# A change to a kernel

A Trainium2 kernel in raw Bass. Each change is traced through the code before it is run; then its result is given, and at the end why.

## The inputs

From the reference program:

~~~python
D_MODEL = 1024
BATCH = 1
SEQ = 1024
DEPTH = 1
DEC_BATCH = 8
DEC_SEQ = 8
PAST_LEN = 8192
PAGE_SIZE = 128
D_MIX = D_MODEL
RG_WIDTH = D_MIX // 2
RG_HEADS = 8
RG_HEAD_DIM = RG_WIDTH // RG_HEADS
CONV_WIDTH = 4
RG_C = 8.0
GLA_WIDTH = D_MIX - RG_WIDTH
GLA_HEADS = 4
GLA_DV = GLA_WIDTH // GLA_HEADS
GLA_DK = GLA_DV // 2
GLA_KEY_WIDTH = GLA_HEADS * GLA_DK
GLA_GATE_RANK = 16
GLA_GATE_NORMALIZER = 16.0
GLA_CHUNK = 32
D_FF = 2816
N_MEM = 256
XA_HEADS = 4
XA_HEAD_DIM = D_MODEL // XA_HEADS
EPS = 1e-6
OFF_RG_X = 0
OFF_RG_Y = OFF_RG_X + RG_WIDTH
OFF_Q = OFF_RG_Y + RG_WIDTH
OFF_K = OFF_Q + GLA_KEY_WIDTH
OFF_V = OFF_K + GLA_KEY_WIDTH
OFF_G = OFF_V + GLA_WIDTH
OFF_A = OFF_G + GLA_WIDTH
D_IN = OFF_A + GLA_GATE_RANK
kernel_name = "hymba_rglru_gla_macaron_memxattn_step"
~~~

The reference program's inputs, by name, type and shape:

~~~text
x_prompt: float32 [1, 1024, 1024]
x_sample: float32 [8, 8, 1024]
cache_mem_k: float32 [8, 256, 4, 256]
cache_mem_v: float32 [8, 256, 4, 256]
state_conv: float32 [8, 3, 512]
state_rglru: float32 [8, 512]
state_gla: float32 [8, 4, 64, 128]
mem_prompt: float32 [1, 256, 1024]
ffn1_norm: float32 [1024]
ffn1_w_gate: float32 [1024, 2816]
ffn1_w_up: float32 [1024, 2816]
ffn1_w_down: float32 [2816, 1024]
mix_norm: float32 [1024]
w_in: float32 [1024, 2576]
conv_w: float32 [4, 512]
conv_b: float32 [512]
rg_w_a: float32 [8, 64, 64]
rg_b_a: float32 [8, 64]
rg_w_x: float32 [8, 64, 64]
rg_b_x: float32 [8, 64]
rg_lambda: float32 [512]
rg_out_norm: float32 [512]
gla_w_a2: float32 [16, 256]
gla_b_a2: float32 [256]
gla_out_norm: float32 [128]
w_out: float32 [1024, 1024]
xattn_norm: float32 [1024]
mem_norm: float32 [1024]
w_cq: float32 [1024, 1024]
w_ck: float32 [1024, 1024]
w_cv: float32 [1024, 1024]
w_co: float32 [1024, 1024]
ffn2_norm: float32 [1024]
ffn2_w_gate: float32 [1024, 2816]
ffn2_w_up: float32 [1024, 2816]
ffn2_w_down: float32 [2816, 1024]
final_norm: float32 [1024]
~~~

## The kernel

This version passes the check below. Parts that the changes do not touch are left out, as marked.

~~~python
from contextlib import ExitStack
import concourse.bass as bass
from concourse import mybir
P = 128
D = 1024
KT = D // P
FF = 2816
FT = FF // P
SEQ, NSEQ, TS = 1024, 8, 8
SAMPLE = NSEQ * TS
TOK = SEQ + SAMPLE
MEM = 256
HEADS = 4
# ... lines 14 to 17 left out
NS = [384, 384, 320]
NMAX = 384
# ... lines 20 to 30 left out
V_EPS = 87
NV = 88
# ... lines 33 to 35 left out
ITS = FT // 2
FFN_TILES = 6 * ITS
STAGE_TILES = {"rg": (0, 8), "gla": (8, 12), "out": (20, 8), "memk": (28, 8), "memv": (36, 8), "cq": (44, 8), "co": (52, 8)}
STAGES = [("rg", 0), ("gla", 0), ("rg", 1), ("out", 0), ("gla", 1), ("rg", 2), ("out", 1), ("gla", 2),
          ("memk", 0), ("memv", 0), ("out", 2), ("cq", 0), ("co", 0), ("cq", 1), ("co", 1), ("cq", 2), ("co", 2)]
FIRST = {}
# ... lines 42 to 50 left out
def ffn_step(first, s):
    return (s % 2, s // 2) if first else (s // 3, s % 3)
class Norm:
    def __init__(self, kind, n, groups, rows, N, outs):
        self.kind, self.n, self.groups, self.rows, self.N, self.outs = kind, n, groups, rows, N, outs
        self.T = (N + P - 1) // P
GATES = [0, 4, 1, 5, 2, 6, 3, 7]
NORMS = {}
# ... lines 59 to 72 left out
    before = list(NORMS.values())
    a.quads = a.groups * a.rows // 4
    a.sq0 = sum(b.quads for b in before)
    a.sum0 = sum(b.quads for b in before if b.rows > 1)
    a.out0 = sum(b.outs for b in before)
    NORMS[kind, n] = a
for _k in [("ffn1", 0), ("ffn1", 1), ("ffn1", 2), ("mix", 0), ("mix", 1), ("rgo", 0), ("glo", 0), ("mix", 2), ("rgo", 1),
           ("glo", 1), ("mem", 0), ("rgo", 2), ("glo", 2), ("xan", 0), ("xan", 1), ("xan", 2),
           ("ffn2", 0), ("ffn2", 1), ("ffn2", 2), ("fin", 0), ("fin", 1), ("fin", 2)]:
    _norm(*_k)
TURN = {}
_used, _filled = [0] * 8, [0] * 8
_next = {0: 0, 4: 0}
def _turn(*key, full=True):
    ring = 0 if key[0] == "sc" or key[1] in ("ffn1", "ffn2") else 4
    if key[:3] in (("st", "ffn2", 0), ("rb", "ffn2", 0)):
        ring = 4
    b = ring + _next[ring] % 4
    _next[ring] += 1
    TURN[key] = (b, _used[b], _filled[b])
    _used[b] += 1
    _filled[b] += full
def _spread_turns(kind, n):
    for g in range(NORMS[kind, n].groups):
        _turn("rb", kind, n, g)
def _norm_turns(kind, n):
    _turn("st", kind, n, full=False)
# ... lines 100 to 183 left out
_turn("ot", 2, 3)
_spread_turns("ffn2", 0)
_norm_turns("ffn2", 1)
_norm_turns("ffn2", 2)
for _n in range(3):
    _norm_turns("fin", _n)
def program(nc, a, out):
    base = (nc.sbuf_base + 63) // 64 * 64
    end = nc.sbuf_usable_end
    ctx = ExitStack()
    with ctx:
        def at(name, shape, offset, dtype=F32):
            offset = (offset + 31) // 32 * 32
            size = 4
            for s in shape[1:]:
                size *= s
            assert offset + size <= end, (name, offset + size - end)
            return nc.alloc_sbuf_tensor_at(name, shape, dtype, offset=offset), offset + size
        x, o = at("x", [P, KT, TOK], base)
        sq, o = at("sq", [P, 4, NMAX], o)
        cst, o = at("cst", [P, NC_A], o)
        vec, o = at("vec", [P, NV], o)
        rgc, o = at("rgc", [P, 8, 4], o)
        st, o = at("st", [P, 2, 2, 12], o)
        sel, o = at("sel", [P, 8], o)
        o = (o + 63) // 64 * 64
        w_sb, ffn_end = at("w_sb", [P, 2, 6, 1024], o, F32R)
        w_raw, _ = at("w_raw", [P, 2, 6, 1024], o)
        w_hi_sb, w_lo_sb, raw = w_sb[:, 0], w_sb[:, 1], w_raw[:, 1]
# ... lines 213 to 223 stand in the diff
            a_lo[n], o = at(f"a_lo{n}", [P, KT, NS[n]], o, F32R)
        h_hi, h_lo = [None] * 2, [None] * 2
        frow, _ = at("frow", [P, 4, TOK], o)
        for i in range(2):
            h_hi[i], o = at(f"h_hi{i}", [P, TOK], o, F32R)
            h_lo[i], o = at(f"h_lo{i}", [P, TOK], o, F32R)
        sil, o = at("sil", [P, 2, NMAX], o)
        sq_b, _ = at("sq_b", [P, 4, NMAX], o - 4 * 2 * NMAX)
# ... lines 232 to 236 left out
        S, _ = at("S", [P, 8, 2, P], hole_hi)
        pt0, _ = at("pt0", [P, 2 * HEADS, P], hole_hi + slot)
        cmix, q = at("cmix", [P, NCONST - NC_A], hole_lo)
        pt1, _ = at("pt1", [P, 2 * HEADS, P], q)
# ... lines 241 to 243 left out
        pr, _ = at("pr", [P, 2, HEADS, MEM], hole_raw)
# ... lines 245 to 263 left out
        B, _ = at("B", [P, 2, NMAX], o)
        I, _ = at("I", [P, 4, NMAX], o + 4 * 4 * NMAX)
# ... lines 266 to 268 left out
        E_, _ = at("E_", [P, 2, NMAX], q)
        T_, _ = at("T_", [P, 4, NMAX], o + 4 * 4 * NMAX)
        osb, _ = at("osb", [P, 4, NMAX], o + 4 * 4 * NMAX)
        qa, _ = at("qa", [P, KT, NMAX], o)
# ... lines 273 to 278 left out
        s0, _ = at("s0", [P, NSEQ, 2, P], o2)
# ... lines 280 to 282 left out
        al, _ = at("al", [P, NMAX], o)
# ... lines 284 to 306 left out
        ps = ctx.enter_context(nc.psum_tensor("ps", [P, 8, 512], F32))
        ones, ident = cst[:, C_ONES:C_ONES + P], cst[:, C_ID:C_ID + P]
        def mixc(c0, n):
            return cmix[:, c0 - NC_A:c0 - NC_A + n]
        def sem(name):
            return ctx.enter_context(nc.semaphore(name))
        raw_in = [sem(f"raw_in{k}") for k in range(6)]
        x_in = [sem(f"x_in{n}") for n in range(3)]
        const_in, mix_in, mem_in, state_in, s0_in = [sem(k) for k in ("const_in", "mix_in", "mem_in", "state_in", "s0_in")]
        kc_in = [sem(f"kc_in{k}") for k in range(6)]
        stored, states_stored, y_stored = sem("stored"), sem("states_stored"), sem("y_stored")
        w_hi, w_lo = sem("w_hi"), sem("w_lo")
        stage_in, stage_out = [sem(f"stage_in{k}") for k in range(3)], [sem(f"stage_out{k}") for k in range(3)]
        stage_hi, stage_lo = sem("stage_hi"), sem("stage_lo")
        gu_done, silu_done, h_done, hhi_done, hid_done = [sem(k) for k in ("gu_done", "silu_done", "h_done", "hhi_done", "hid_done")]
        down_done, x_added = sem("down_done"), sem("x_added")
        tile_done, evicted = sem("tile_done"), sem("evicted")
        squared, summed, sq_used = sem("squared"), sem("summed"), sem("sq_used")
# ... lines 325 to 330 stand in the diff
        bank_free = [sem(f"bank_free{b}") for b in range(8)]
        dve_chain, act_chain = sem("dve_chain"), sem("act_chain")
        lam_done, pads_done = sem("lam_done"), sem("pads_done")
        taps_in, taps_out = sem("taps_in"), sem("taps_out")
        conv_done, mult_ready, rg_out = sem("conv_done"), sem("mult_ready"), sem("rg_out")
        decay_done, root_mult, y_done = sem("decay_done"), sem("root_mult"), sem("y_done")
        soft_done, eneg_done, edb_done, silug_done = [sem(k) for k in ("soft_done", "eneg_done", "edb_done", "silug_done")]
        b_out, db_out = sem("b_out"), sem("db_out")
        max_done, pr_done, ohi_done = sem("max_done"), sem("pr_done"), sem("ohi_done")
        maxs_done, ss_done, sv_done = sem("maxs_done"), sem("ss_done"), sem("sv_done")
        block = ctx.enter_context(nc.Block())
        def bank(*key):
            return ps[:, TURN[key][0], :]
        def fill_wait(eng, *key):
            b, used, _ = TURN[key]
            if used:
                eng.wait_ge(bank_free[b], used)
        def full_wait(eng, *key):
            b, _, filled = TURN[key]
# ... lines 350 to 354 left out
        def read_wait(eng, *key):
            b, used, _ = TURN[key]
            eng.wait_ge(bank_free[b], used + 1)
        def tokens(n):
            return slice(OFFS[n], OFFS[n] + NS[n])
# ... lines 360 to 366 left out
        GATE_UP_STEPS = 6 * ITS
        DOWNS = 3 * KT * ITS
        def wait_source(eng, kind, n):
            if kind == "ffn1":
                eng.wait_ge(x_in[n], 16)
            elif kind == "mix":
                eng.wait_ge(x_added, DOWNS - 3 * KT + KT * (n + 1))
            elif kind == "rgo":
                eng.wait_ge(rg_out, n + 1)
            elif kind == "glo":
                for t in range(TT):
                    for e in range(2):
                        read_wait(eng, "o", n, t, e)
# ... lines 380 to 385 left out
            elif kind == "fin":
                eng.wait_ge(x_added, 2 * DOWNS - 3 * KT + KT * (n + 1))
        def sample_rows(dst, b):
            c = NPROMPT[2] + TS * b
            return dst[:, :, c:c + TS].rearrange("p (h c) t -> p h c t", c=2)
        def sample_cols(q, b):
# ... lines 392 to 400 stand in the diff
            return frow[:, 2 * i % 4:2 * i % 4 + 2, TOK - NS[n]:TOK]
        def pair_halves(kind, n, i):
            hi, lo = (xh[n], xl[n]) if kind == "mix" else (a_hi[n], a_lo[n])
            return hi[:, 2 * i:2 * i + 2, 0:NS[n]], lo[:, 2 * i:2 * i + 2, 0:NS[n]]
        def rows_apart(kind, n):
            return kind in ("ffn1", "fin") or kind == "ffn2" and n > 0
        @block.sync
        def _(sp):
            def load_x_half(h, done):
                sp.dma_start(x[:, 4 * h:4 * h + 4, tokens(0)], a["x"].rearrange("(k p) t -> p k t", p=P)[:, 4 * h:4 * h + 4, tokens(0)])\
                  .then_inc(done, 16)
            def load_x(n):
                sp.dma_start(x[:, :, tokens(n)], a["x"].rearrange("(k p) t -> p k t", p=P)[:, :, tokens(n)]).then_inc(x_in[n], 16)
# ... lines 414 to 428 left out
            def ffn_loads(f):
                G, X = f * GATE_UP_STEPS, f * DOWNS
# ... lines 431 to 477 left out
            for t in range(MIX_TILES):
# ... lines 479 to 491 left out
                row = STAGE_TILES[stage[0]][0] + t - FIRST[stage]
# ... lines 493 to 534 left out
        def _(pool):
# ... lines 536 to 560 left out
            halves = [0]
            def norm_sum(kind, n, q, done):
                p = NORMS[kind, n]
                buf = squares(kind, n, q)
                halves[0] += 1
                pool.wait_ge(squared, p.sq0 + q + 1)
                nc.gpsimd.tensor_tensor(buf[:, 0:2, 0:p.N], buf[:, 0:2, 0:p.N], buf[:, 2:4, 0:p.N], ALU.add).then_inc(pool_half, 1)
                pool.wait_ge(pool_half, halves[0])
                nc.gpsimd.tensor_tensor(buf[:, 0, 0:p.N], buf[:, 0, 0:p.N], buf[:, 1, 0:p.N], ALU.add).then_inc(done, 1)
# ... lines 570 to 581 left out
            norm_sum("mem", 0, 1, summed)
            norm_sum("rgo", 2, 0, summed)
            for n in range(3):
                norm_sum("xan", n, 0, summed)
                norm_sum("xan", n, 1, summed)
# ... lines 587 to 595 stand in the diff
            def link(ins):
                chain[0] += 1
                ins.then_inc(act_chain, 1)
                act.wait_ge(act_chain, chain[0])
            def prep(slot_, uses):
                act.wait_ge(raw_in[slot_], 16 * uses)
                nc.scalar.activation(w_hi_sb[:, slot_, :], raw[:, slot_, :], ACT.Copy).then_inc(w_hi, 1)
            mix_uses = MIX_TILES // RING
            def ffn_prep(f, it, k):
                before = f * (ITS + (mix_uses if k < RING else 0))
                prep(k, before + it + 1)
            def stage_prep(it, j):
                act.wait_ge(stage_in[j % 3], 16 * (2 * it + j // 3 + 1))
                nc.scalar.activation(st_w[:, j % 3, 0, :], st_raw[:, j % 3, 1, :], ACT.Copy).then_inc(stage_hi, 1)
# ... lines 610 to 618 stand in the diff
                        if before and not rows_apart(*before[0]):
                            act.wait_ge(normed, p.out0)
# ... lines 621 to 629 stand in the diff
                        if p.sq0 + q >= 2:
                            act.wait_ge(sq_used, p.sq0 + q - 1)
# ... lines 632 to 640 stand in the diff
                if kind == "glo":
                    ins = nc.scalar.activation(sq[:, 3, 0:p.N], bank("st", kind, n)[:, 0:p.N], ACT.Sqrt, bias=vec[:, V_EPS:V_EPS + 1],
                                               scale=1.0 / P)
                    release(ins, "st", kind, n)
                    return
                ins = nc.scalar.activation(st[:, p.index % 2, 0, 0:m], bank("st", kind, n)[:, 0:m], ACT.Sqrt, bias=vec[:, V_EPS:V_EPS + 1],
                                           scale=1.0 / (P * p.rows))
                release(ins, "st", kind, n)
            def norm(kind, n):
                norm_squares(kind, n)
                norm_root(kind, n)
            def pair_highs(kind, n):
                for i in range(4):
                    if i < 3:
                        act.wait_ge(rows_out, 3 * PAIRED.index((kind, n)) + i + 1)
                    else:
                        read_wait(act, "rb", kind, n, 0)
                    nc.scalar.activation(pair_halves(kind, n, i)[0], pair_rows(kind, n, i), ACT.Copy).then_inc(hi_out, 1)
# ... lines 659 to 665 stand in the diff
                    N = NS[n]
                    nc.scalar.activation(sil[:, s % 2, 0:N], ps[:, 4 + 2 * (s % 2), 0:N], ACT.Silu).then_inc(silu_done, 1)
                def body(it, first, last):
                    q0 = 6 * it
# ... lines 670 to 696 left out
                    else:
                        step(q0, 0, first)
                        for k in (4, 5):
                            ffn_prep(f, it, k)
                            step(q0, k - 3, first)
                    if f == 0 and not last:
# ... lines 703 to 708 stand in the diff
                    if not last:
                        if first:
                            ffn_prep(f, it + 1, 0)
                        ffn_prep(f, it + 1, 1)
                    step(q0, 5, first)
                    if not last:
                        ffn_prep(f, it + 1, 2)
                        ffn_prep(f, it + 1, 3)
                        if f == 0:
# ... lines 718 to 726 stand in the diff
                body(ITS - 1, False, True)
            act.dma_start(cst[:, :], a["consts"][:, 0:NC_A]).then_inc(const_in, 16)
            act.dma_start(vec[:, 0:NV], a["vectors"]).then_inc(const_in, 16)
            act.wait_ge(sqrt_ready, 1)
            nc.scalar.activation(st[:, 1, 0, 0:1], st[:, 0, 0, 0:1], ACT.Sqrt)
# ... lines 732 to 888 left out
            out_hi(2, 1)
            sample_probs_copy(3)
            for q in range(4):
# ... lines 892 to 901 stand in the diff
            def link(ins):
                chain[0] += 1
                ins.then_inc(dve_chain, 1)
                dve.wait_ge(dve_chain, chain[0])
            def norm_scale(kind, n):
                p = NORMS[kind, n]
                m = p.groups * p.T
                read_wait(dve, "st", kind, n)
                if p.index >= 2:
                    k2, n2 = list(NORMS)[p.index - 2]
                    full_wait(dve, "rb", k2, n2, NORMS[k2, n2].groups - 1)
                if kind == "glo":
                    nc.vector.reciprocal(sq[:, 3, 0:p.N], sq[:, 3, 0:p.N]).then_inc(scaled, 1)
                    return
                nc.vector.reciprocal(st[:, p.index % 2, 1, 0:m], st[:, p.index % 2, 0, 0:m]).then_inc(scaled, 1)
            def norm_sum(kind, n, q):
                p = NORMS[kind, n]
                dve.wait_ge(squared, p.sq0 + q + 1)
                buf = squares(kind, n, q)
                link(nc.vector.tensor_tensor(buf[:, 0:2, 0:p.N], buf[:, 0:2, 0:p.N], buf[:, 2:4, 0:p.N], ALU.add))
                nc.vector.tensor_tensor(buf[:, 0, 0:p.N], buf[:, 0, 0:p.N], buf[:, 1, 0:p.N], ALU.add).then_inc(summed, 1)
# ... lines 923 to 928 left out
            def norm_rows(kind, n, between=None):
# ... lines 930 to 933 left out
                for half in range(p.groups * p.rows // 4):
                    for r in range(4):
                        row = 4 * half + r
# ... lines 937 to 940 left out
                        dst = yb[:, row, tokens(n)] if kind == "fin" else rowbuf[:, r, :]
# ... lines 942 to 960 left out
                    if kind == "rgo":
                        hi, lo = mo_hi[:, 0:4, 0:N], mo_lo[:, 0:4, 0:N]
                    elif kind == "glo":
                        hi, lo = mo_hi[:, 4:8, 0:N], mo_lo[:, 4:8, 0:N]
                    elif kind in ("ffn1", "ffn2"):
                        hi, lo = a_hi[n][:, rows, :], a_lo[n][:, rows, :]
                    elif kind == "mix":
                        hi, lo = xh[n][:, rows, 0:N], xl[n][:, rows, 0:N]
                    elif kind == "mem":
                        hi, lo = xm_hi[:, rows, :], xm_lo[:, rows, :]
                    else:
                        hi, lo = xq_h[n][:, rows, 0:N], xq_l[n][:, rows, 0:N]
# ... lines 973 to 992 left out
            def pair_low(kind, n, i):
                hi, lo = pair_halves(kind, n, i)
# ... lines 995 to 1002 left out
            def fin_rows(n, lo, hi):
                p = NORMS["fin", n]
                for row in range(lo, hi):
                    if row == 0:
                        full_wait(dve, "rb", "fin", n, 0)
                    c = GAINS["fin"] + row
                    ins = nc.vector.scalar_tensor_tensor(out=yb[:, row, tokens(n)], in0=x[:, row, tokens(n)], scalar=vec[:, c:c + 1],
                                                         in1=bank("rb", "fin", n, 0)[:, 0:p.N], op0=ALU.mult, op1=ALU.mult)
                    if row == 3:
                        ins.then_inc(normed, 1)
                    elif row == 5 and n == 2:
                        ins.then_inc(y_pair, 1)
                    elif row == 7:
                        release(ins, "rb", "fin", n, 0)
            def norm_wait_free(kind, n):
                if kind == "mix" and n == 0:
                    dve.wait_ge(gu_done, GATE_UP_STEPS)
# ... lines 1020 to 1027 left out
            def norm(kind, n):
                norm_head(kind, n)
                norm_wait_free(kind, n)
                norm_rows(kind, n)
            def ffn(f):
                G, X, Q = f * GATE_UP_STEPS, f * DOWNS, 3 * KT
# ... lines 1034 to 1041 stand in the diff
                                norm_head("ffn1", 0)
                                norm_pairs("ffn1", 0)
                            norm_head(kinds[0], 1, (1,) if f else (0, 1))
                        if first and s == 1:
                            norm_pairs(kinds[0], 1)
# ... lines 1047 to 1052 left out
                        dve.wait_ge(silu_done, G + q0 + s + 1)
                        if f or not first or s >= 2:
                            dve.wait_ge(hid_done, G + q0 + s - 1)
                        nc.vector.tensor_tensor(hf[:, s % 2, 0:N], sil[:, s % 2, 0:N], ps[:, b + 1, 0:N], ALU.mult).then_inc(h_done, 1)
                        if f or not first:
                            dve.wait_ge(down_done, X + Q * it - Q + KT * (n + 1))
                        dve.wait_ge(h_done, G + q0 + s + 1)
                        nc.vector.tensor_copy(h_hi[ft][:, tokens(n)], hf[:, s % 2, 0:N]).then_inc(hhi_done, 1)
# ... lines 1061 to 1066 stand in the diff
                            dve.wait_ge(down_done, d + 1)
                            if f or not first:
# ... lines 1069 to 1075 stand in the diff
                            add(2)
                            norm_sum(kinds[1], 0, 1)
                            for m in range(3, KT):
                                add(m)
                            norm_scale(kinds[1], 0)
                        elif last and n == 2 and f == 0:
                            norm_wait_free("mix", 0)
                            for i in range(4):
                                pair_scale("mix", 0, i)
                                if i:
                                    pair_low("mix", 0, i - 1)
# ... lines 1087 to 1096 stand in the diff
                body(0, True)
                with dve.Fori(1, ITS - 1) as it:
                    body(it, False)
                body(ITS - 1, False, True)
            nc.vector.memset(st[:, 0, 0, 0:1], 1.0).then_inc(sqrt_ready, 1)
# ... lines 1102 to 1401 left out
            for n in range(3):
# ... lines 1403 to 1434 left out
                for j in range(8):
                    evict("co", n, j)
                    if n == 2 and j == 4:
# ... lines 1438 to 1448 stand in the diff
            def split_mm(dst, w_h, w_l, x_h, x_l, start, stop):
                nc.tensor.matmul(dst, w_h, x_h, start=start, stop=False)
                nc.tensor.matmul(dst, w_h, x_l, start=False, stop=False)
                return nc.tensor.matmul(dst, w_l, x_h, start=False, stop=stop)
            def norm_stats(kind, n, quads=(0, 1)):
                p = NORMS[kind, n]
                dst = bank("st", kind, n)
# ... lines 1456 to 1465 stand in the diff
                        pe.wait_ge(squared, p.sq0 + q + 1)
                    if kind == "glo":
                        for g in range(HEADS):
                            ins = nc.tensor.matmul(dst[32 * g:32 * g + 32, 0:p.N], ones[:, 0:32], sq[:, g, 0:p.N], start=True, stop=True)
                        ins.then_inc(sq_used, 1)
                        continue
                    for g in range(p.groups):
                        for t in range(p.T):
                            c = min(t * P, p.N - P)
# ... lines 1475 to 1480 stand in the diff
                if kind == "glo":
                    if n == 0:
                        pe.wait_ge(sel_done, 1)
                    for g in range(HEADS):
                        rows = slice(32 * g, 32 * g + 32)
                        fill_wait(pe, "rb", kind, n, g)
                        filled(nc.tensor.matmul(bank("rb", kind, n, g)[:, 0:p.N], sel[rows, 0:1].to_broadcast([32, P]),
                                                sq[rows, 3, 0:p.N], start=True, stop=True), "rb", kind, n, g)
                    return
                for g in range(p.groups):
                    fill_wait(pe, "rb", kind, n, g)
                    for t in range(p.T):
                        w = min(P, p.N - t * P)
                        col = g * p.T + t
                        ins = nc.tensor.matmul(bank("rb", kind, n, g)[:, t * P:t * P + w], st[:, p.index % 2, 1, col:col + 1].to_broadcast([P, P]),
                                               ident[:, P - w:P], start=True, stop=True)
                    filled(ins, "rb", kind, n, g)
            def norm(kind, n):
                norm_stats(kind, n)
                norm_spread(kind, n)
            def ffn(f):
                kinds = (("ffn1", "mix"), ("ffn2", "fin"))[f]
# ... lines 1503 to 1510 stand in the diff
                        if first and ft == 0 and not paired:
                            pe.wait_ge(normed, NORMS[kinds[0], n].out0 + 2)
                        if n == 0:
                            pe.wait_ge(w_lo, T0 + 6 * it + 2 * ft + 2)
                        if f or not first or s >= 2:
                            pe.wait_ge(h_done, G + 6 * it + s - 1)
                        for u in range(2):
                            w = 2 * ft + u
                            for k in range(KT):
                                if paired and u == 0 and k % 2 == 0:
# ... lines 1521 to 1526 stand in the diff
                            if u:
                                ins.then_inc(gu_done, 1)
                            if first and s in (0, 2):
# ... lines 1530 to 1555 stand in the diff
                body(ITS - 1, False, True)
            def weights_wait(k4, group):
                pe.wait_ge(raw_in[k4], 16 * (ITS + group + 1))
            def tile(t, k4, group, hi, lo, N, norm_of=None, half_of=None, bank_after=None):
                weights_wait(k4, group)
                if isinstance(t, int) and t < 4:
                    pe.wait_ge(x_added, DOWNS - 3 + t)
# ... lines 1563 to 1566 left out
                for k in range(KT):
                    if norm_of in PAIRED and k % 2 == 0:
                        pe.wait_ge(normed, NORMS[norm_of].out0 + k // 2 + 1)
                    elif norm_of and norm_of not in PAIRED and k in (0, 4):
                        pe.wait_ge(normed, NORMS[norm_of].out0 + k // 4 + 1)
# ... lines 1572 to 1586 left out
            def token_tiles(first, hi, lo, N, between=lambda k4: None, banks=0, behind=0):
                pe.wait_ge(evicted, first - behind)
                for k4 in range(4):
                    weights_wait(k4, first // RING)
                    for kk in range(2):
                        k = 2 * k4 + kk
                        c = slice(kk * 512, kk * 512 + 512)
                        for i in range((N + P - 1) // P):
                            r = slice(i * P, min(N, i * P + P))
                            dst = ps[0:r.stop - r.start, banks + i, :]
# ... lines 1597 to 1615 left out
            def low_rank(n):
                N = NS[n]
                fill_wait(pe, "low", n)
                for kk in range(2):
                    for part in (xh[n], xl[n]):
                        first, last = kk == 0 and part is xh[n], kk == 1 and part is xl[n]
# ... lines 1622 to 1645 left out
                        ins = nc.tensor.matmul(bank("at", n, t, e)[0:w, p * w:p * w + w], E_[rows, p, cols], qs[rows, p, cols],
                                               start=True, stop=True)
# ... lines 1648 to 1662 left out
            def gla_out(n, t):
# ... lines 1664 to 1679 left out
                for p in range(2):
                    for at_, width, state in parts:
                        last = p == 1 and at_ + width == w
                        for e in range(2):
                            rows = slice(64 * e, 64 * e + 64)
                            ins = nc.tensor.matmul(bank("o", n, t, e)[:, p * P + at_:p * P + at_ + width], state[rows, p, :],
                                                   qs[rows, p, t * P + at_:t * P + at_ + width], start=False, stop=(at_ + width == w),
                                                   skip_group_check=True)
# ... lines 1688 to 1834 left out
            def sample_attend(q):
                read_wait(pe, "pt", 2, 2, q)
                fill_wait(pe, "pv", 2, 2, q)
                for b in (2 * q, 2 * q + 1):
                    i = NSEQ + b
                    pe.wait_ge(kc_in[i % 6], 16 * (i // 6 + 1))
                    for mc in range(2):
                        for h in range(HEADS):
                            c = mc * D + h * MEM
                            ins = nc.tensor.matmul(bank("pv", 2, 2, q)[32 * h:32 * h + 32, (b % 2) * MEM:(b % 2 + 1) * MEM],
                                                   pts[:, b, mc, 32 * h:32 * h + 32], cache(i)[:, c:c + MEM], start=(mc == 0), stop=(mc == 1),
                                                   skip_group_check=True)
# ... lines 1847 to 1878 left out
            for n in range(3):
# ... lines 1880 to 1901 left out
                else:
# ... lines 1903 to 1925 left out
                    for q in range(2):
                        read_wait(pe, "sc", 2, 1, q)
                        read_wait(pe, "sc", 2, 2, 2 + q)
                        for t in range(2):
                            read_wait(pe, "pv", 2, t, q)
                    for q in range(4):
                        read_wait(pe, "ot", 2, q)
                    read_wait(pe, "pv", 2, 1, 1)
                if n < 2:
                    one("co", n, 0, mo_hi, mo_lo, NS[n], half_of=n)
                    for j in range(1, 8):
                        one("co", n, j, mo_hi, mo_lo, NS[n])
                else:
# ... lines 1939 to 1949 stand in the diff
    import numpy as np
    import concourse.bacc as bacc
    from concourse.bass_utils import run_bass_kernel_spmd
# ... lines 1953 to 2022 left out
~~~

## The check

Each version is built for the chip and then run in the instruction-level simulator with its race detector on. The run must end, and the outputs must be finite and agree with the reference within bounds. A version can fail by a data race, a semaphore race, a deadlock, NaN or inf, wrong values, a read of memory that it has not written, or a refusal by the build. The simulator fills memory that was never written with NaN and refuses most reads of bytes that still belong to an earlier tile.

## Change 1, to the kernel above

~~~diff
--- before.py
+++ after.py
@@ -213,11 +213,12 @@
         ffn_lo = o + 6 * 4096
         st_w, _ = at("st_w", [P, 3, 2, 1024], ffn_end, F32R)
         st_raw, operands = at("st_raw", [P, 3, 2, 1024], ffn_end)
+        fin_sq, q = at("fin_sq", [P, 2, 4, NMAX], ffn_end)
+        last_sq, q = at("last_sq", [P, 8, NS[2]], q)
+        assert q <= operands
         o = operands
         split = nc.dram_tensor("split", [ROWS, P, 2, 1024], F32, kind="Internal").ap()
-        yb, q = at("yb", [P, KT, TOK], operands)
-        sq_c, q = at("sq_c", [P, 4, NMAX], q)
-        sq_d, _ = at("sq_d", [P, 4, NMAX], q)
+        yb, _ = at("yb", [P, KT, TOK], operands)
         a_hi, a_lo = [None] * 3, [None] * 3
         for n in range(3):
             a_hi[n], o = at(f"a_hi{n}", [P, KT, NS[n]], o, F32R)
@@ -325,6 +326,7 @@
         x_half_in, sqrt_ready = sem("x_half_in"), sem("sqrt_ready")
         rows_out, hi_out = sem("rows_out"), sem("hi_out")
         pool_half, pool_summed, y_pair = sem("pool_half"), sem("pool_summed"), sem("y_pair")
+        last_squared, last_summed, last_added, last_used = [sem(k) for k in ("last_squared", "last_summed", "last_added", "last_used")]
         scaled, normed = sem("scaled"), sem("normed")
         sel_done = sem("sel_done")
         bank_full = [sem(f"bank_full{b}") for b in range(8)]
@@ -392,9 +394,9 @@
             v = bank("ot", 2, q)[:, b % 2 * MEM:(b % 2 + 1) * MEM].rearrange("p (c h t) -> p h c t", c=2, h=HEADS)
             return v[:, :, :, TS * (b % 4):TS * (b % 4) + TS]
         def squares(kind, n, q):
-            if (kind, n) == ("fin", 2):
-                return (sq_c, sq_d)[q]
-            return sq_b if q and (kind == "fin" or (kind, n) in (("ffn1", 0), ("ffn1", 1), ("mix", 0), ("ffn2", 1))) else sq
+            if kind == "fin":
+                return fin_sq[:, q]
+            return sq_b if q and ((kind, n) in (("ffn1", 0), ("ffn1", 1), ("mix", 0), ("ffn2", 1))) else sq
         def pair_rows(kind, n, i):
             if kind == "mix":
                 return sq[:, 2 * i % 4:2 * i % 4 + 2, 0:NS[n]]
@@ -587,9 +589,12 @@
             norm_sum("ffn2", 0, 0, summed)
             norm_sum("ffn2", 0, 1, summed)
             ffn(1)
-            norm_sum("fin", 1, 0, pool_summed)
-            norm_sum("fin", 1, 1, pool_summed)
-            norm_sum("fin", 2, 0, pool_summed)
+            norm_sum("fin", 0, 0, pool_summed)
+            norm_sum("fin", 0, 1, pool_summed)
+            pool.wait_ge(last_squared, 1)
+            nc.gpsimd.tensor_tensor(last_sq[:, 0:2, :], last_sq[:, 0:2, :], last_sq[:, 2:4, :], ALU.add).then_inc(pool_half, 1)
+            pool.wait_ge(pool_half, halves[0] + 1)
+            nc.gpsimd.tensor_tensor(last_sq[:, 0, :], last_sq[:, 0, :], last_sq[:, 1, :], ALU.add).then_inc(last_summed, 1)
         @block.scalar
         def _(act):
             chain = [0]
@@ -610,9 +615,7 @@
             def norm_squares(kind, n, quads=(0, 1)):
                 p = NORMS[kind, n]
                 for q in quads[:p.quads]:
-                    if (kind, n) == ("fin", 2):
-                        act.wait_ge(x_added, 2 * DOWNS - KT + 4 * q + 4)
-                    elif q == 0:
+                    if q == 0:
                         wait_source(act, kind, n)
                     if q == 0:
                         before = [k for k, v in NORMS.items() if v.index == p.index - 1]
@@ -621,9 +624,8 @@
                     if kind == "ffn1" and n == 0 and q:
                         act.wait_ge(x_half_in, 16)
                     if kind == "fin":
-                        if n < 2:
+                        if n:
                             act.wait_ge(sq_used, p.sq0 + q - 1)
-                        act.wait_ge(hid_done, 2 * GATE_UP_STEPS)
                     elif kind == "mix" and n == 0 and q:
                         act.wait_ge(hid_done, GATE_UP_STEPS)
                     elif kind == "ffn1" and p.sq0 + q < 5:
@@ -632,9 +634,17 @@
                     elif p.sq0 + q:
                         act.wait_ge(sq_used, p.sq0 + q)
                     nc.scalar.activation(squares(kind, n, q)[:, :, 0:p.N], norm_source(kind, n, q), ACT.Square).then_inc(squared, 1)
+            def last_squares(lo, hi):
+                act.wait_ge(x_added, 2 * DOWNS - KT + hi)
+                nc.scalar.activation(last_sq[:, lo:hi, :], x[:, lo:hi, tokens(2)], ACT.Square).then_inc(last_squared, 1)
+            def early_table(function):
+                nc.scalar.activation(st[:, 0, 1, 11:12], vec[:, V_EPS:V_EPS + 1], function)
             def norm_root(kind, n):
                 p = NORMS[kind, n]
-                act.wait_ge(sq_used, p.sq0 + p.quads)
+                if (kind, n) == ("fin", 2):
+                    act.wait_ge(last_used, 1)
+                else:
+                    act.wait_ge(sq_used, p.sq0 + p.quads)
                 m = p.groups * p.T
                 if p.index >= 2:
                     act.wait_ge(scaled, p.index - 1)
@@ -659,7 +669,7 @@
             def ffn(f):
                 kinds = (("ffn1", "mix"), ("ffn2", "fin"))[f]
                 def step(q0, s, first):
-                    _, n = ffn_step(first, s)
+                    _, n = ffn_step(first or isinstance(q0, int) and q0 == 6 * (ITS - 1) and f == 1, s)
                     act.wait_ge(gu_done, f * GATE_UP_STEPS + q0 + s + 1)
                     if f or not first or s >= 2:
                         act.wait_ge(h_done, f * GATE_UP_STEPS + q0 + s - 1)
@@ -703,6 +713,20 @@
                         for j in range(3):
                             stage_prep(it, j)
                     step(q0, 3, first)
+                    if f and last:
+                        norm("fin", 0)
+                        early_table(ACT.Silu)
+                        norm_squares("fin", 1)
+                        step(q0, 4, first)
+                        norm_root("fin", 1)
+                        early_table(ACT.Silu)
+                        step(q0, 5, first)
+                        early_table(ACT.Sqrt)
+                        last_squares(0, 4)
+                        last_squares(4, 6)
+                        last_squares(6, 8)
+                        norm_root("fin", 2)
+                        return
                     if not (first or last):
                         ffn_prep(f, it + 1, 0)
                     step(q0, 4, first)
@@ -718,9 +742,8 @@
                             for j in range(3, 6):
                                 stage_prep(it, j)
                     else:
-                        norm(kinds[1], 0)
-                        if f == 0:
-                            pair_highs("mix", 0)
+                        norm("mix", 0)
+                        pair_highs("mix", 0)
                 body(0, True, False)
                 with act.Fori(1, ITS - 1) as it:
                     body(it, False, False)
@@ -892,10 +915,6 @@
                 sample_out_hi(q)
             norm_squares("ffn2", 1, (0,))
             ffn(1)
-            norm_squares("fin", 1)
-            norm_squares("fin", 2)
-            norm_root("fin", 1)
-            norm_root("fin", 2)
         @block.vector
         def _(dve):
             chain = [0]
@@ -1034,8 +1053,8 @@
                 kinds = (("ffn1", "mix"), ("ffn2", "fin"))[f]
                 def body(it, first, last=False):
                     q0 = 6 * it
-                    for s in range(6):
-                        ft, n = ffn_step(first, s)
+                    def hidden(s):
+                        ft, n = ffn_step(first or last and f == 1, s)
                         N = NS[n]
                         if first and s == 0:
                             if f == 0:
@@ -1061,6 +1080,8 @@
                         dve.wait_ge(hhi_done, G + q0 + s + 1)
                         nc.vector.tensor_tensor(h_lo[ft][:, tokens(n)], hf[:, s % 2, 0:N], h_hi[ft][:, tokens(n)].bitcast(F32), ALU.subtract)\
                           .then_inc(hid_done, 1)
+                    for s in range(4 if last and f else 6):
+                        hidden(s)
                     for n in range(3):
                         def add(m):
                             d = X + Q * it + KT * n + m
@@ -1069,7 +1090,29 @@
                                 dve.wait_ge(x_added, d - Q + 1)
                             nc.vector.scalar_tensor_tensor(out=x[:, m, tokens(n)], in0=ps[:, m % 4, 0:NS[n]], scalar=0.5,
                                                            in1=x[:, m, tokens(n)], op0=ALU.mult, op1=ALU.add).then_inc(x_added, 1)
-                        if last and n == 1:
+                        if last and f and n < 2:
+                            for m in range(KT):
+                                add(m)
+                            if n:
+                                norm_scale("fin", 0)
+                                norm_sum("fin", 1, 0)
+                                norm_sum("fin", 1, 1)
+                                fin_rows(0, 0, 4)
+                                hidden(4)
+                                norm_scale("fin", 1)
+                                fin_rows(0, 4, 8)
+                                fin_rows(1, 0, 6)
+                                hidden(5)
+                                fin_rows(1, 6, 8)
+                        elif last and f:
+                            for m in range(KT):
+                                add(m)
+                                if m == 6:
+                                    dve.wait_ge(last_squared, 2)
+                                    nc.vector.tensor_tensor(last_sq[:, 4, :], last_sq[:, 4, :], last_sq[:, 5, :], ALU.add).then_inc(last_added, 1)
+                            dve.wait_ge(last_squared, 3)
+                            nc.vector.tensor_tensor(last_sq[:, 6, :], last_sq[:, 6, :], last_sq[:, 7, :], ALU.add).then_inc(last_added, 1)
+                        elif last and n == 1:
                             add(0)
                             norm_sum(kinds[1], 0, 0)
                             add(1)
@@ -1087,10 +1130,6 @@
                                 add(2 * i)
                                 add(2 * i + 1)
                             pair_low("mix", 0, 3)
-                        elif last and n == 2:
-                            for m in range(KT):
-                                fin_rows(0, m, m + 1)
-                                add(m)
                         else:
                             for m in range(KT):
                                 add(m)
@@ -1438,11 +1477,7 @@
                         norm_sum("ffn2", 1, 0)
             dve.wait_ge(evicted, MIX_TILES)
             ffn(1)
-            norm_scale("fin", 1)
-            norm_sum("fin", 2, 1)
-            fin_rows(1, 0, 4)
             norm_scale("fin", 2)
-            fin_rows(1, 4, 8)
             fin_rows(2, 0, 8)
         @block.tensor
         def _(pe):
@@ -1456,10 +1491,10 @@
                 for q in quads[:p.quads]:
                     if q == 0:
                         fill_wait(pe, "st", kind, n)
-                    if kind == "fin" and n and (n, q) != (2, 1):
-                        pe.wait_ge(pool_summed, 2 * (n - 1) + q + 1)
-                    elif kind == "fin" and n:
-                        pe.wait_ge(summed, NORMS["fin", 1].sum0 + 1)
+                    if (kind, n) == ("fin", 0):
+                        pe.wait_ge(pool_summed, q + 1)
+                    elif kind == "fin":
+                        pe.wait_ge(summed, NORMS["fin", 0].sum0 + q + 1)
                     elif p.rows > 1:
                         pe.wait_ge(summed, p.sum0 + q + 1)
                     else:
@@ -1475,6 +1510,17 @@
                             ins = nc.tensor.matmul(dst[:, g * p.T + t:g * p.T + t + 1], squares(kind, n, q)[:, g, c:c + P], ones[:, 0:1],
                                                    start=(q == 0 and g == 0 and t == 0), stop=(q == p.quads - 1), skip_group_check=True)
                     ins.then_inc(sq_used, 1)
+            def last_stats(row, first, last):
+                p = NORMS["fin", 2]
+                dst = bank("st", "fin", 2)
+                if first:
+                    fill_wait(pe, "st", "fin", 2)
+                for t in range(p.T):
+                    c = min(t * P, p.N - P)
+                    ins = nc.tensor.matmul(dst[:, t:t + 1], last_sq[:, row, c:c + P], ones[:, 0:1],
+                                           start=(first and t == 0), stop=last, skip_group_check=True)
+                if last:
+                    ins.then_inc(last_used, 1)
             def norm_spread(kind, n):
                 p = NORMS[kind, n]
                 pe.wait_ge(scaled, p.index + 1)
@@ -1503,8 +1549,9 @@
                 T0 = f * FFN_TILES
                 G, X, Q = f * GATE_UP_STEPS, f * DOWNS, 3 * KT
                 def body(it, first, last=False):
-                    for s in range(6):
-                        ft, n = ffn_step(first, s)
+                    grouped = first or last and f == 1
+                    def gate_up(s):
+                        ft, n = ffn_step(grouped, s)
                         if first and s == 0 and f == 0:
                             norm("ffn1", 0)
                         paired = first and ft == 0 and (kinds[0], n) in PAIRED
@@ -1521,6 +1568,8 @@
                                     pe.wait_ge(normed, NORMS[kinds[0], n].out0 + k // 2 + 1)
                                 if first and s == 1 and u == 0 and k == 4:
                                     norm_spread(kinds[0], 1)
+                                if f and last and (s, u, k) == (5, 0, 4):
+                                    norm_spread("fin", 1)
                                 c = slice(k * P, k * P + P)
                                 ins = split_mm(ps[:, 4 + 2 * (s % 2) + u, 0:NS[n]], w_hi_sb[:, w, c], w_lo_sb[:, w, c],
                                                a_hi[n][:, k, :], a_lo[n][:, k, :], k == 0, k == KT - 1)
@@ -1530,26 +1579,59 @@
                                 norm_stats(kinds[0], n + 1, (u,))
                             if first and s == 3 and u == 0:
                                 norm_spread(kinds[0], 2)
+                            if f and last and (s, u) == (4, 0):
+                                norm_spread("fin", 0)
+                    def down(n, m, fts=(0, 1)):
+                        if (f or not first or KT * n + m >= 4) and 0 in fts:
+                            pe.wait_ge(x_added, X + Q * it + KT * n + m - 3)
+                        c = slice(m * P, m * P + P)
+                        for ft in fts:
+                            ins = split_mm(ps[:, m % 4, 0:NS[n]], w_hi_sb[:, 4 + ft, c], w_lo_sb[:, 4 + ft, c],
+                                           h_hi[ft][:, tokens(n)], h_lo[ft][:, tokens(n)], ft == 0, ft == 1)
+                        if 1 in fts:
+                            ins.then_inc(down_done, 1)
+                    if f and last:
+                        for s in range(4):
+                            gate_up(s)
+                        pe.wait_ge(w_lo, T0 + 6 * it + 6)
+                        for n in range(2):
+                            pe.wait_ge(hid_done, G + 6 * it + 2 * n + 2)
+                            for m in range(KT):
+                                if n and m == 6:
+                                    norm_stats("fin", 0, (0,))
+                                down(n, m)
+                        norm_stats("fin", 0, (1,))
+                        gate_up(4)
+                        norm_stats("fin", 1)
+                        gate_up(5)
+                        pe.wait_ge(hid_done, G + 6 * it + 5)
+                        for m in range(4):
+                            down(2, m, (0,))
+                        pe.wait_ge(hid_done, G + 6 * it + 6)
+                        for m in range(4):
+                            down(2, m, (1,))
+                        for m in range(4, KT):
+                            down(2, m)
+                        last_rows = [(last_summed, 1, 0), (last_added, 1, 4), (last_added, 2, 6)]
+                        for i, (done, count, row) in enumerate(last_rows):
+                            pe.wait_ge(done, count)
+                            last_stats(row, i == 0, i == 2)
+                        norm_spread("fin", 2)
+                        return
+                    for s in range(6):
+                        gate_up(s)
                     pe.wait_ge(w_lo, T0 + 6 * it + 6)
                     for n in range(3):
                         pe.wait_ge(hid_done, G + 6 * it + (2 * n + 2 if first else 3 + n + 1))
                         for m in range(KT):
                             if last and n == 1 and m == 4:
                                 pe.wait_ge(h_done, G + GATE_UP_STEPS)
-                                norm_stats(kinds[1], 0, (0,))
+                                norm_stats("mix", 0, (0,))
                             if last and n == 1 and m == 6:
-                                norm_stats(kinds[1], 0, (1,))
+                                norm_stats("mix", 0, (1,))
                             if last and n == 2 and m == 1:
-                                norm_spread(kinds[1], 0)
-                            if last and n == 2 and m == 6 and f:
-                                norm_stats("fin", 1, (0,))
-                            if f or not first or KT * n + m >= 4:
-                                pe.wait_ge(x_added, X + Q * it + KT * n + m - 3)
-                            c = slice(m * P, m * P + P)
-                            for ft in range(2):
-                                ins = split_mm(ps[:, m % 4, 0:NS[n]], w_hi_sb[:, 4 + ft, c], w_lo_sb[:, 4 + ft, c],
-                                               h_hi[ft][:, tokens(n)], h_lo[ft][:, tokens(n)], ft == 0, ft == 1)
-                            ins.then_inc(down_done, 1)
+                                norm_spread("mix", 0)
+                            down(n, m)
                 body(0, True)
                 with pe.Fori(1, ITS - 1) as it:
                     body(it, False)
@@ -1939,11 +2021,6 @@
                     tiles(FIRST["co", n], 2, mo_hi, mo_lo, NS[n])
             pe.wait_ge(evicted, MIX_TILES)
             ffn(1)
-            norm_stats("fin", 1, (1,))
-            norm_stats("fin", 2, (0,))
-            norm_spread("fin", 1)
-            norm_stats("fin", 2, (1,))
-            norm_spread("fin", 2)
 _OUTS = {"y": (D, TOK), "mem_k": (P, KT, MEM), "mem_v": (P, 2, D), "conv_p": (P, 4, 3), "h": (P, 4, 1 + NSEQ), "s_p": (P, 2, P),
          "conv_s": (P, 4, NSEQ, 3), "s_s": (P, NSEQ, 2, P)}
 def kernel(**inputs):
~~~

### Trace

1. The hunks in order.
- Buffers: `fin_sq` [P,2,4,384] and `last_sq` [P,8,320] are laid over `st_w`/`st_raw` at `ffn_end`. `sq_c` and `sq_d` go.
- Semaphores: `last_squared`, `last_summed`, `last_added`, `last_used` are new.
- `squares`: every "fin" quad now uses `fin_sq[:, q]`.
- GpSimd tail: it sums fin 0 and then rows 0 to 3 of `last_sq`.
- ScalarE: waits for fin change. `last_squares` and `early_table` are new. The last trip of `ffn(1)` runs fin 0 and fin 1 between steps 3, 4 and 5.
- VectorE: `hidden(s)` is split out. In the last trip steps 4 and 5 come after the adds of n = 1, mixed with `fin_rows` of 0 and 1.
- TensorE: `gate_up`, `down` and `last_stats` are split out. The last trip runs gate steps 0 to 3, downs of n = 0 and 1, gate steps 4 and 5, then downs of n = 2, with fin norms between.
- Tails after `ffn(1)` shrink. No hunk touches `_turn` or the `TURN` order.

2. Space. `fin_sq` takes 2·4·384·4 = 12288 bytes and `last_sq` 8·320·4 = 10240, together 22528. The stage buffer is 3·2·1024·4 = 24576, so `assert q <= operands` holds. `stage_prep` is called only where `f == 0`, so ScalarE does not prepare into these bytes in the second FFN. Other users of the region in the mixing stage would be in left-out lines. On the printed lines the first writes follow late `x_added` counts.

3. Step mapping. With `first or last and f == 1`, `ffn_step` gives (0,0), (1,0), (0,1), (1,1), (0,2), (1,2) for s = 0..5. ScalarE's test `q0 == 6 * (ITS - 1) and f == 1` selects the same trip, with ITS = 11 and q0 = 60. All three engines agree. At s = 1 TensorE waits `w_lo` for `2 * ft + 2` = 4 tiles. Those weights are prepared in the previous trip.

4. Split downs. `down(2, m, (0,))` opens banks 0 to 3 with `ft == 0` as start, and `(1,)` closes them. The banks differ, so no group clears another's bits. `hid_done` at G+6·it+5 covers ft 0 and +6 covers ft 1. `down_done` fires once per m, which matches `d + 1`.

5. Can the engines wait in a ring? ScalarE's fin 0 squares need the n = 0 adds, and those need only downs of n = 0. GpSimd sums them, and TensorE takes q 0 at n = 1, m = 6 and q 1 after the downs. VectorE finishes the n = 1 adds, then `norm_scale("fin", 0)`, whose root ScalarE issues before step 4. `norm_spread("fin", 0)` in `gate_up(4)` waits `scaled`, already given. `hidden(4)` needs Silu 4, which needs `gate_up(4)`. That in turn waits `h_done` only up to step 3. Fin 1's spread inside `gate_up(5)` needs `norm_scale("fin", 1)`, which follows `hidden(4)`. No cycle appears.

6. The last block's counts. `last_squares` is called with hi = 4, 6, 8, waiting `x_added` at 2·DOWNS − 4, −2 and −0. GpSimd waits 1, VectorE 2 and 3, TensorE `last_summed` 1, `last_added` 1 and 2. The row pairs are complete: row 0 holds 0 to 3, row 4 holds 4 and 5, row 6 holds 6 and 7. The in-place adds use fp32 SBUF on both sides and are legal.

7. Which PSUM banks do the fin norms use? `ring = 0 if key[0] == "sc" or key[1] in ("ffn1", "ffn2") else 4`. For ("st", "fin", n) and ("rb", "fin", n, g), `key[1]` is "fin", so the ring is banks 4 to 7. Gates write `ps[:, 4 + 2 * (s % 2) + u]`: step 4 writes banks 4 and 5, step 5 writes banks 6 and 7. Before the change, fin norms began only after `pe.wait_ge(h_done, G + GATE_UP_STEPS)`, when no gate output remained. That wait now guards only "mix". The new code runs fin 0 and fin 1 around gates 4 and 5. Does anything keep them apart?

8. The waits of `gate_up` in this trip, those of the fin spreads apart, are `w_lo` (only n = 0) and `h_done` at G+6·it+s−1. At s = 4 that is three hidden steps, at s = 5 four. For the gates there is no `fill_wait` and no `bank_free` wait. The fin turns in their turn wait `bank_free`, which gates never raise. So the two uses of banks 4 to 7 do not see each other.

9. The starting place in the ring depends on left-out turns, so each case is tried. The fin turns are consecutive: st0, rb0, st1, rb1 (the spread turn taken as following its statistics turn, as `_norm_turns` suggests; its tail is left out). They take four different banks.
- rb0 in bank 4: the spread comes after u = 0 of `gate_up(4)` and overwrites the gate sum before ScalarE's Silu has any ordering against it.
- rb0 in bank 5: u = 1 of `gate_up(4)` follows at once and writes over it while VectorE's `fin_rows(0, 0, 4)` reads.
- rb0 in bank 6: `gate_up(5)` at u = 0, k = 0 writes bank 6. VectorE reads rb0 in `fin_rows(0, 4, 8)` after `hidden(4)`. The only wait of `gate_up(5)` ahead of that write is for `hidden(3)`, so nothing orders the two.
- rb0 in bank 7: u = 1 of `gate_up(5)` follows the fin 1 spread, which waits `scaled` from `norm_scale("fin", 1)`. That comes before `fin_rows(0, 4, 8)`, so these reads still are not ordered with the write.

10. Could bank 7 be saved by a later wait? In that case st1 is bank 4. `norm_stats("fin", 1)` follows `gate_up(4)` and waits only for `bank_free`, which gates never raise, and for `summed`, which VectorE gives before `hidden(4)`. ScalarE's Silu of bank 4 may still be pending, so that placement adds a second conflict. Every placement leaves a TensorE write unordered with a ScalarE or VectorE read of the same bank.

11. The Trainium skill's PSUM page says TensorE writing a bank × quadrant while ScalarE or VectorE reads it is a collision that the hardware does not arbitrate, whatever the columns. These tiles cover all partitions. The values are damaged too, since the gate's start matmul overwrites the gain rows, or the spread overwrites a gate sum.

12. Remaining: `early_table` writes `st[:, 0, 1, 11:12]`, outside the three fin columns. `rows_apart` skips the `normed` wait for fin. `fin_sq` for n = 1 waits `sq_used` at sq0 − 1 and sq0, which are fin 0's own two quads.

13. Weighing. Buffers, counts and order close without a deadlock. The fin norms stay in ring 4 while gates 4 and 5 use the same four banks without a shared semaphore. Wrong values would follow as well, but the race detector should meet the unordered accesses first. The forecast is a data race on PSUM banks 4 to 7 in the last trip of `ffn(1)`.

Verdict before the run: it fails with a data race (chance of passing: 5 in 100).

### Result

The version failed with a data race.

~~~text
PsumBankConflict: PSUM bank conflict (core 0): Activation READ(ps) and the earlier DVE READ(ps) both use PSUM bank 4, partitions 0-31, and nothing orders them: the earlier instruction is DVE instruction #1658 and engine Activation is only synchronized with DVE instructions through #1650.
Prior Instruction I-4103 : DVE TensorScalarPtr out=[dt.float32@yb_62_set+3264:[[8704, 128], [1, 384]]] in=[dt.float32@x_49_set+3264:[[8704, 128], [1, 384]], dt.float32@vec_52_set+43:[[88, 128], [1, 1]], dt.float32@ps_set+2048:[[4096, 128], [1, 384]]] op0=AluOpType.mult reverse0=False op1=AluOpType.mult reverse1=False apply_transpose=False is_tensor_scalar_addr=False is_scalar_tensor_tensor=True is_tensor_tensor_scan=False negate_second_output=False  update:S[normed]++1
Current Instruction I-1805 : ACT Activation wait:S[h_done]>=129 out=[dt.float32@sil_74_set:[[768, 128], [1, 320]]] in=[dt.float32@ps_set+2048:[[4096, 128], [1, 320]], 0, 1, 0] func=ActivationFunctionType.Silu  update:S[silu_done]++1
Prior Instruction Traceback:
  File 
~~~

## Trying a fix

Step 9 of the trace found this in its bank 4 case: `fin_rows(0, 0, 4)`, row 3, reads `ps_set+2048`; step 4's Silu (`h_done` 129 = 66+60+3) reads there too. Fin banks must be clear of live gates, and a bank shared with `down` needs `read_wait`.

~~~diff
--- before.py
+++ after.py
@@ -89,4 +89,6 @@
         ring = 4
     b = ring + _next[ring] % 4
+    if key[1] == "fin":
+        b = 7 if key[0] == "st" else (3, 4, 5)[key[2]]
     _next[ring] += 1
     TURN[key] = (b, _used[b], _filled[b])
@@ -1607,4 +1609,6 @@
                         pe.wait_ge(hid_done, G + 6 * it + 5)
                         for m in range(4):
+                            if m == TURN["rb", "fin", 0, 0][0]:
+                                read_wait(pe, "rb", "fin", 0, 0)
                             down(2, m, (0,))
                         pe.wait_ge(hid_done, G + 6 * it + 6)
~~~

Bank 3 is free once the n = 1 adds precede `scaled`, and `read_wait` guards its next `down`. Bank 7 holds statistics only before gate 5 or after `hidden(5)`; fin 1 enters bank 4 after `hidden(4)`. The release of bank 3 needs only gate 4, so no ring of waits appears. `TURN` recounts the semaphores. Left-out store waits and users of the `fin_sq` region remain the main risk. Chance of passing: 77 in 100.

The patched version failed with a data race.

~~~text
RaceCondition: Single-core race (core 0)
WRITE(st_54) without proper synchronization with prior op WRITE(st_54) which is Activation instruction #613, but this WRITE is only synchronized with Activation instructions through #612.
Prior Instruction I-1809 : ACT Activation out=[dt.float32@st_54_set+23:[[48, 128], [1, 1]]] in=[dt.float32@vec_52_set+87:[[88, 128], [1, 1]], 0, 1, 0] func=ActivationFunctionType.Silu 
Current Instruction I-1813 : ACT Activation out=[dt.float32@st_54_set+23:[[48, 128], [1, 1]]] in=[dt.float32@vec_52_set+87:[[88, 128], [1, 1]], 0, 1, 0] func=ActivationFunctionType.Sqrt 
~~~

### A second try, on top of the first

The PSUM conflict no longer shows; the first cause and patch answered that message, and the run now meets a fault behind it. `early_table` writes `st[:, 0, 1, 11:12]`, element 12 + 11 = 23 of 48, on every call. I-1809 is the Silu call after `norm_root("fin", 1)`; I-1813 is the Sqrt call after `step(q0, 5, first)`. Between them ScalarE waits in step 5 for `gu_done` and `h_done`, and neither count follows I-1809's completion, so ScalarE stands at its #612 while the earlier write is #613. The change's own helper, through its single scratch element, set this off; step 12 checked only the fin columns. A repair must order the writes or separate them. One element per call needs no wait: fin uses three columns, so 9, 10 and 11 are outside them.

~~~diff
--- before.py
+++ after.py
@@ -640,6 +640,9 @@
                 act.wait_ge(x_added, 2 * DOWNS - KT + hi)
                 nc.scalar.activation(last_sq[:, lo:hi, :], x[:, lo:hi, tokens(2)], ACT.Square).then_inc(last_squared, 1)
+            early_column = [8]
             def early_table(function):
-                nc.scalar.activation(st[:, 0, 1, 11:12], vec[:, V_EPS:V_EPS + 1], function)
+                early_column[0] += 1
+                c = early_column[0]
+                nc.scalar.activation(st[:, 0, 1, c:c + 1], vec[:, V_EPS:V_EPS + 1], function)
             def norm_root(kind, n):
                 p = NORMS[kind, n]
~~~

The three calls in the last trip now write elements 21, 22 and 23 of `st`, which never overlap each other or the three fin columns, so this race closes without a new wait. No earlier norm fills columns 9 to 11 of `st`. What remains is a fault after I-1813: the counts of `last_squares` close on the printed lines, while the left-out waits of the stores stay unseen. Chance of passing: 80 in 100.

The patched version passed the check.

The run confirms both patches together, not each line alone; the patched version was not run on a chip. Both faults are cured, and `down(2, 3, (0,))` now waits for fin 0's rows. "needs only gate 4" is false: `fin_rows(0, 4, 8)` follows `norm_scale("fin", 1)`. "only before gate 5" is false: fin 1's statistics can stay in bank 7 until its spread inside `gate_up(5)`. That columns 9 to 11 are idle rests on left-out lines. No printed line reads the scratch values, so on the printed lines the second patch changes no output: it ends the overlap of writes that the detector reported.

## Why change 1 failed

The message and the Trainium skill's PSUM page give the first rule: two engines on one PSUM bank and quadrant have to be ordered, reads against reads included. In the kernel before, TensorE waited `h_done` at `G + GATE_UP_STEPS` ahead of the fin statistics, so no gate sum was live.

The second fault had a rule of its own: the race detector asks that two ScalarE writes of one element be ordered through a wait or an explicit drain, even though both are on one engine and even if nobody uses the value.

On a chip. The page reports wrong reads from such collisions. Silu also waits for u = 1, issued after the spread, so it takes the overwritten sum every time (values not run).

The trace in hindsight. The forecast was right. Steps 7 and 8 decided it: ring 4 for "fin" against the gates' banks, with no shared semaphore.

Step 9 is false in its bank 4 case, "before ScalarE's Silu has any ordering against it": Silu waits `gu_done` of u = 1, which TensorE issues after the spread, so the overwrite is certain and not a race. The unordered pair of the message, VectorE's row read against Silu, is two reads, which step 9 did not name; the first try credits it with the whole fault.

Step 5 is false in "waits `h_done` only up to step 3": the wait counts three hidden steps, 0 to 2, as step 8 has it. Step 11 misnames the `rb` tile as "gain rows": it holds the inverse roots that `norm_spread` broadcasts from `st`, while the gains are in `vec`.

Step 12 compared the scratch element of `early_table` with the fin columns but not with its own other calls, and so missed the second race.

Step 9's order of turns was assumed from left-out lines. The message settles that fin 0's `rb` was in bank 4. The patched version gives each fin turn its bank by name, so its choice of banks no longer rests on that order.

To carry over. When work is moved between matmuls whose outputs sit in fixed PSUM banks, list the banks its turns can take, and check that no write lands on a tile still to be read, and that every access by one engine is ordered against another engine's accesses to the same bank and quadrant, two reads included. Check a scratch element against every call that writes it, too.
